# A change to a kernel

A Trainium2 kernel in raw Bass. Each change is traced through the code before it is run; then its result is given, and at the end why.

## The inputs

From the reference program:

~~~python
D_MODEL = 1024
BATCH = 1
SEQ = 256
DEPTH = 2
CTX_LEN = 256
GRID_W = 64
CHUNK = 64
CONV_W = 5
EPS = 1e-6
SSD_HEAD_DIM = 64
SSD_INNER = D_MODEL
SSD_HEADS = SSD_INNER // SSD_HEAD_DIM
SSD_GROUPS = 2
SSD_STATE = 128
SSD_CONV_DIM = SSD_INNER + 2 * SSD_GROUPS * SSD_STATE
GLA_HEADS = 4
GLA_KEY = D_MODEL // 2
GLA_VAL = D_MODEL
GLA_DK = GLA_KEY // GLA_HEADS
GLA_DV = GLA_VAL // GLA_HEADS
GLA_GATE_RANK = 16
GLA_GATE_NORM = 16.0
GDN_DK = 128
GDN_DV = 128
GDN_QK_HEADS = D_MODEL // GDN_DK
GDN_V_HEADS = 2 * GDN_QK_HEADS
GDN_KEY = GDN_QK_HEADS * GDN_DK
GDN_VAL = GDN_V_HEADS * GDN_DV
GDN_CONV_DIM = 2 * GDN_KEY + GDN_VAL
D_FF = ((8 * D_MODEL + 3 * 256 - 1) // (3 * 256)) * 256
EV_SPLITS = (SSD_INNER, SSD_CONV_DIM, SSD_HEADS, SSD_HEADS,
             GLA_KEY, GLA_KEY, GLA_VAL, GLA_VAL, GLA_GATE_RANK, GLA_GATE_RANK)
EV_IN = sum(EV_SPLITS)
EV_OUT = SSD_INNER + GLA_VAL
OD_IN = sum(OD_SPLITS)
OD_OUT = GDN_VAL
~~~

The reference program's inputs, by name, type and shape:

~~~text
x: float32 [1, 256, 1024]
c: float32 [1, 1024]
ctx: float32 [1, 256, 1024]
c_ctx: float32 [1024]
mod_w: float32 [2, 1024, 6144]
mod_b: float32 [2, 6144]
norm_mix: float32 [2, 1024]
norm_ffn: float32 [2, 1024]
ffn_w1: float32 [2, 1024, 2816]
ffn_w3: float32 [2, 1024, 2816]
ffn_w2: float32 [2, 2816, 1024]
ev_w_in: float32 [1, 1024, 5696]
ssd_conv_w: float32 [1, 5, 1536]
ssd_conv_b: float32 [1, 1536]
ssd_dt_bias: float32 [1, 2, 16]
ssd_a_log: float32 [1, 2, 16]
ssd_d: float32 [1, 16]
ssd_norm: float32 [1, 1024]
gla_gate_w: float32 [1, 2, 16, 512]
gla_gate_b: float32 [1, 2, 512]
gla_norm: float32 [1, 256]
ev_w_out: float32 [1, 2048, 1024]
od_w_in: float32 [1, 1024, 6208]
gdn_conv_w: float32 [1, 5, 4096]
gdn_dt_bias: float32 [1, 2, 16]
gdn_a_log: float32 [1, 2, 16]
gdn_norm: float32 [1, 128]
od_w_out: float32 [1, 2048, 1024]
final_norm: float32 [1024]
~~~

## The kernel

This version passes the check below. Parts that the changes do not touch are left out, as marked.

~~~python
from contextlib import ExitStack
import numpy as np
import concourse.bass as bass
from concourse import mybir
P = 128
F32 = mybir.dt.float32
ALU = mybir.AluOpType
ACT = mybir.ActivationFunctionType
AX_X = mybir.AxisListType.X
D = 1024
KC = D // P
CTX = 256
LAT = 256
T = CTX + LAT
TT = T // P
# ... lines 16 to 22 left out
SSD_H = 16
SSD_P = 64
SSD_G = 2
# ... lines 26 to 36 left out
RING = 3
# ... lines 38 to 41 left out
DIRS = (0, 1)
TILE_AT = ((0, 1, 2, 3), (1, 0, 3, 2))
COLS = {}
def _cols():
    at = 0
# ... lines 47 to 53 left out
ROWV = {"dtb0": 0, "alog0": 32, "dskip": 64, "dtb1": 80, "alog1": 112}
NROW = 144
# ... lines 56 to 93 left out
def gdn_masks():
    s = np.arange(64)[:, None]
    x = np.arange(64)[None, :]
    beyond = (s > x, s < x)
# ... lines 98 to 250 left out
def backbone(nc, x_in, w_in, cols_in, rows_in, gate_in, const_in, out):
    plan = make_plan()
    ctx = ExitStack()
    with ctx:
# ... lines 255 to 273 left out
        ws = sb("ws", [P, 9216])
        arena = sb("arena", [P, 20480])
        extra = sb("extra", [P, 3072])
        psum = ctx.enter_context(nc.psum_tensor("psum", [P, 8, 512], F32))
# ... lines 278 to 283 left out
        def area(where, start, *dims):
            n = int(np.prod(dims))
            a = where[:, start:start + n]
            assert start + n <= where.shape[1], (start, dims)
            names = "abcd"[:len(dims)]
            if len(dims) == 1:
                return a
            kw = {names[i]: dims[i] for i in range(len(dims) - 1)}
            return a.rearrange(f"p ({' '.join(names)}) -> p {' '.join(names)}", **kw)
        ident, ones, le, ge, gt, lt = (cm(n) for n in ("ident", "ones", "le", "ge", "gt", "lt"))
        upto_incl = (le, ge)
        beyond = (gt, lt)
        row_bc = small[:, 0:NROW]
# ... lines 297 to 299 left out
        edge = area(small, 256, TT, 96)
        dt = area(small, 640, TT, 32)
        da = area(small, 768, TT, 32)
        tmp128 = area(small, 896, TT, 32)
        raw = area(ws, 0, 2, 2, CTX + 2 * PAD)
        conv = area(ws, 1040, 2, T)
        conv_out = area(ws, 2064, 2, T)
# ... lines 307 to 310 left out
        gate_act = area(ws, 0, 4, T)
        mixT = area(arena, 0, 16, T)
        z0 = area(arena, 0, TT, D)
        x0 = area(arena, 8192, TT, D)
        y0 = area(arena, 12288, TT, D)
# ... lines 316 to 326 stand in the diff
        KEYS_AFTER = 2048
        q0 = area(arena, 4096, TT, GLA_H, P)
        k0 = area(arena, 4096 + KEYS_AFTER, TT, GLA_H, P)
        v0 = area(arena, 8192, TT, D)
# ... lines 331 to 333 left out
        qk = [area(ws, 2048 * i, 8, 2, P) for i in range(3)]
        att0 = area(ws, 6144, 2, 2, P)
        kdec0 = area(ws, 6656, 3, 2 * P)
        st_gla = area(ws, 7424, GLA_H, GLA_DV)
        mod_piece = area(extra, 2048, 512)
        mod1_home = hT[:, :, :].rearrange("p a b -> p (a b)").rearrange("p (a b) -> p a b", a=2)
        k_tok0 = area(extra, 0, TT, 512)
        near = wide[:, 0, 0:2 * NEAR * 32]
        near_sum = wide[:, 1, 0:64].rearrange("p (h c) -> p h c", h=2)
        near_mask = [const[:, CI[f"msk{d}"]:CI[f"msk{d}"] + 2, :].rearrange("p a b -> p (a b)")[:, 0:NEAR * 32] for d in DIRS]
        tile_decay = area(stat, 22, 3, 2)
        gtmp = area(ws, 0, 1024)
        gate = extra[0:2 * RANK + 1, 2048:3072]
# ... lines 347 to 434 left out
        def halves(h):
            return slice(64 * h, 64 * h + 64)
# ... lines 437 to 449 left out
        def tile(d, k):
            return slice(TILE_AT[d][k] * P, (TILE_AT[d][k] + 1) * P)
        def latent_tile(d, k):
            return slice((TILE_AT[d][k] - 2) * P, (TILE_AT[d][k] - 1) * P)
# ... lines 454 to 462 left out
        steps = {e: sem(f"{e}_step") for e in ("act", "dve", "pool")}
        S = {n: sem(n) for n in """
            ab_ln ab_raw beta c_ready decay dt_ln dt_raw edge edge_sums eps_set final_ready gk
# ... lines 466 to 472 stand in the diff
                     for stage in ("xbc", "qkv")}
        s_masks = sem("gdn_masks_loaded")
        s_x = sem("stream_loaded")
# ... lines 476 to 485 left out
            def own(ins, s):
                counts[id(s)] = counts.get(id(s), 0) + 1
                eng.wait_ge(s, counts[id(s)])
            def link(ins):
                own(ins.then_inc(steps, 1), steps)
# ... lines 491 to 495 left out
        def conv_dest(stage, t):
            if stage == "xbc":
                return None if t < 8 else bT[:, t - 8] if t < 10 else cT[:, t - 10]
# ... lines 499 to 514 left out
        def _(sp):
# ... lines 516 to 521 left out
            for n, (ncol, kc, release) in enumerate(plan.blocks):
# ... lines 523 to 541 left out
                if n >= FIRST + RING:
                    kind, value = plan.blocks[n - RING][2]
                    if kind == "rows" and value > LATE:
                        sp.wait_ge(S["mod_rows"], value - LATE)
                    else:
                        sp.wait_ge({"done": s_done, "used": s_used, "rows": S["late_rows"], "z": S["z_done"]}[kind], value)
# ... lines 548 to 552 left out
        def _(pe):
            def mm(o, l, r, start=True, stop=True):
                return nc.tensor.matmul(o, l, r, start=start, stop=stop)
# ... lines 556 to 575 left out
            def late_columns(q):
                pe.wait_ge(S["late_copied"], q + 1)
                if q > 0:
                    pe.wait_ge(S["late_taken"], q)
# ... lines 580 to 630 left out
            def first_values(jj):
                ids, first = plan.stages["v0"][0]
                w = slot(ids[0], CB, KC)
                if jj == 0:
                    block_ready(ids[0])
                    bank_free(first)
                    pe.wait_ge(S["z_taken"], 7)
                for c in range(KC):
                    last = mm(psum[:, first % 4, jj * CB:(jj + 1) * CB], hT[:, c, jj * P:(jj + 1) * P], w[:, c, :],
                              start=(c == 0), stop=(c == KC - 1))
                if jj == 1:
                    last.then_inc(s_done, 1)
# ... lines 643 to 726 left out
            def norm_sum(tag, c):
                lo = NORMS[tag][2] * CTX
                pe.wait_ge(S["square"], NORM_AT[tag][0] * KC + c + 1)
                mm(psum[:, 5, lo:T], ones, wide[:, c % 2, lo:T], start=(c == 0), stop=(c == KC - 1)).then_inc(S["square_used"], 1)
# ... lines 731 to 784 left out
            def turn_dt():
                pe.wait_ge(S["dt_copied"], 1)
                pe.wait_ge(conv_sems["xbc"]["tr_taken"], 10)
                for j in range(TT):
                    last = mm(psum[:, 7, j * 32:(j + 1) * 32], dtT[:, j * P:(j + 1) * P], ident[32:64, 32:64])
# ... lines 790 to 812 left out
            def gdn_edges():
                pe.wait_ge(S["decay"], 2)
# ... lines 815 to 817 left out
                    mm(psum[:, 4, 64 * ty:64 * ty + 64], g_incl[ty], a)
                    mm(psum[:, 4, 128 + 64 * ty:192 + 64 * ty], g_beyond[ty], a)
                for h in range(2):
                    last = mm(psum[:, 5 + h, 0:128], ones[halves(h), :], das[halves(h)].rearrange("p a b -> p (a b)"))
# ... lines 822 to 832 stand in the diff
                g, f, bank = fill // 2, fill % 2, 2 + fill % 2
                block = plan.stages["z0"][g][0][0]
                w = slot(block, CB, KC)
                if sub == 0:
                    if f == 0:
                        block_ready(block)
                    if fill >= 2:
                        pe.wait_ge(S["z_taken"], fill - 1)
                j = 2 * f + sub // 2
                for c in range(sub % 2 * 4, sub % 2 * 4 + 4):
                    last = mm(psum[:, bank, sub // 2 * CB:(sub // 2 + 1) * CB], hT[:, c, j * P:(j + 1) * P], w[:, c, :],
                              start=(c == 0), stop=(c == KC - 1))
                if sub == 3:
                    last.then_inc(S["z_done"], 1)
# ... lines 847 to 897 stand in the diff
                    if MIX_AT[tag][0] + t - 1 > 0:
                        pe.wait_ge(S["mixed"], MIX_AT[tag][0] + t - 1)
                    for j in range(toks):
# ... lines 901 to 903 left out
                        last = nc.tensor.transpose(o, src[:, j, t * P:(t + 1) * P], ident)
                    last.then_inc(S["mix_transposed"], 1)
            def gates(j):
                if j > 0:
                    pe.wait_ge(S["gk"], j)
                for d in DIRS:
                    last = mm(psum[:, 4 + d, :], glT[:, j * P:(j + 1) * P], gate[:, d * 512:(d + 1) * 512])
                last.then_inc(S["gk_raw"], 1)
            def key_tokens(h):
                if h - 1 > 0:
                    pe.wait_ge(S["k_tok"], h - 1)
                for j in range(TT):
                    last = nc.tensor.transpose(psum[:, 6 + h % 2, j * P:(j + 1) * P], k0[:, j, h], ident)
                last.then_inc(S["k_tr"], 1)
            def gla():
                pe.wait_ge(s_levels, 16)
                pe.wait_ge(S["late_taken"], LATE)
# ... lines 921 to 939 left out
                def scores(p):
                    d, k, h0, j = pair_at(p)
                    pe.wait_ge(S["gla_qk"], p + 1)
                    if p > 0:
                        pe.wait_ge(S["gla_masked"], p)
                        pe.wait_ge(S["gla_far"], p)
                    for hh in range(2):
                        for b in range(NEAR):
                            for i in range(4):
                                at = slice(32 * i, 32 * i + 32)
                                o = psum[at, 0, (NEAR * hh + b) * 32:(NEAR * hh + b + 1) * 32]
                                if b < NEAR - 1:
                                    mm(o, qk[p % 3][:, b, hh, at], qk[p % 3][:, b, hh, at])
                                else:
                                    mm(o, k0[:, j, h0 + hh, at], q0[:, j, h0 + hh, at])
                        x5, x6 = qk[p % 3][:, 5, hh], qk[p % 3][:, 6, hh]
                        far = 256 * d + P * hh
                        for i in range(2):
                            s, t = 64 * i + 32 * d, 64 * i + 32 * (1 - d)
                            mm(psum[s:s + 32, 1, far + t:far + t + 32], x5[:, s:s + 32], x5[:, t:t + 32])
                        s, t = 64 * d, 64 * (1 - d)
                        last = mm(psum[s:s + 64, 1, far + t:far + t + 64], x6[:, s:s + 64], x6[:, t:t + 64])
                    last.then_inc(S["gla_scores"], 1)
                def outputs(p):
                    d, k, h0, j = pair_at(p)
# ... lines 965 to 993 left out
            def l2_sums(p):
                for i in (2 * p, 2 * p + 1):
# ... lines 996 to 998 left out
                    mm(psum[:, 4 + i % 2, l2_span(i)], ones, wide[:, i % 2, l2_span(i)]).then_inc(S["l2_sum"], 1)
# ... lines 1000 to 1014 left out
            def gdn():
                def item(b, nl):
# ... lines 1017 to 1045 left out
                    for q in range(4):
                        hq = 4 * (t % 2) + q
# ... lines 1048 to 1200 left out
            mm(psum[:, 7, 0:NROW], ones[0:1, :], rows[0:1, :]).then_inc(S["rows_spread"], 1)
            pe.wait_ge(S["c_ready"], 1)
            modulation0()
            conv_stage("xbc")
            small0()
            for g in range(4):
                gemm("qk0", g, lambda c: hT[:, c, :], KC)
# ... lines 1208 to 1214 stand in the diff
                if g == 1:
                    pe.wait_ge(S["ssd_y"], 16)
                gemm_tok("v0", g, (0, 1, 2, 3), 1 if g == 0 else 0)
            pe.wait_ge(S["gk"], TT)
            between("v0", 3)
            transpose_mix("ssd", y0, 8, TT)
# ... lines 1221 to 1244 left out
        def _(act):
            link, own = in_order(act, steps["act"])
            def f(o, i, func, **kw):
                return nc.scalar.activation(o, i, func, **kw)
            def load_tables(n):
                nc.scalar.add_instruction(mybir.InstLoadActFuncSet(name=nc.get_next_instruction_name(), ins=[], outs=[], act_func_set_id=n))
            def mod_copy(q):
                b = out_of("mod0", q)
                act.wait_ge(s_done, b + 1)
                f(mod_row[:, q * 512:(q + 1) * 512], psum[:, b % 4, :], ACT.Copy).then_inc(s_drained[b % 4], 1)
                act.wait_ge(s_drained[b % 4], b // 4 + 1)
            def late_copy(q):
# ... lines 1257 to 1259 left out
                own(f(late_row, psum[:, 4, :], ACT.Copy).then_inc(S["late_copied"], 1), S["late_copied"])
            def mod1_copy(q, bank):
# ... lines 1262 to 1264 left out
                own(f(mod_piece, psum[:, bank, :], ACT.Copy).then_inc(S["mod_copied"], 1), S["mod_copied"])
            def norm(tag):
# ... lines 1267 to 1272 left out
                for c in range(KC):
                    if n > 0:
                        drained(act, out_of(NORM_OF[tag], c // 2, c % 2))
                    if n * KC + c - 1 > 0:
                        act.wait_ge(S["square_used"], n * KC + c - 1)
                    own(f(wide[:, c % 2, lo:T], xT[:, c, lo:T], ACT.Square).then_inc(S["square"], 1), S["square"])
                    if tag == "mix0" and c % 2 == 1:
                        mod_copy(c // 2)
                act.wait_ge(S["square_used"], (n + 1) * KC)
                link(f(wide[:, 2, lo:T], psum[:, 5, lo:T], ACT.Ln, scale=1.0 / D, bias=eps_col[:, 0:1]))
                own(f(wide[:, 2, lo:T], wide[:, 2, lo:T], ACT.Exp, scale=-0.5).then_inc(S["rs"], 1), S["rs"])
                if tag == "fin":
                    return
                for c in range(KC):
                    for s in range(s_lo, 2):
                        h = hT[:, c, seg(s)]
                        act.wait_ge(S["scaled"], h_before + c * (2 - s_lo) + s - s_lo + 1)
                        own(f(h, h, ACT.Identity, bias=mod[:, i, 24 * which + c, s:s + 1]).then_inc(S["h_ready"], 1), S["h_ready"])
            def conv_stage(stage):
                C = conv_sems[stage]
                n_tiles = CONVS[stage]["tiles"]
                def activate(t):
                    n = transposed(stage, t)
                    sl = span(stage, t)
# ... lines 1297 to 1302 left out
                    if stage == "qkv":
                        o = (dest if t < 8 else dest[:, sl]).rearrange("p (s h b l) -> p s h b l", h=2, b=2, l=64)
                        a = conv[:, t % 2, sl].rearrange("p (s b l) -> p s b l", b=4, l=64)
                        f(o[:, :, 0], a[:, :, 0:4:3, :], ACT.Silu)
                        own(f(o[:, :, 1], a[:, :, 1:3, :], ACT.Silu).then_inc(C["silu"], 1), C["silu"])
                    else:
                        own(f(dest[:, sl], conv[:, t % 2, sl], ACT.Silu).then_inc(C["silu"], 1), C["silu"])
                for t in range(n_tiles):
# ... lines 1311 to 1317 left out
                    f(raw[:, t % 2, s0:s1, PAD:PAD + CTX], psum[:, b % 4, s0 * CTX:T].rearrange("p (s t) -> p s t", t=CTX), ACT.Copy).then_inc(s_drained[b % 4], 1)
# ... lines 1319 to 1329 left out
                activate(n_tiles - 1)
            def log1p_exp_neg_abs(o, i, s):
                link(f(o, i, ACT.Abs))
                link(f(o, o, ACT.Exp, scale=-1.0))
# ... lines 1334 to 1340 stand in the diff
                own(f(z0[:, 2 * f_:2 * f_ + 2, g * CB:(g + 1) * CB], psum[:, 2 + fill % 2, :].rearrange("p (a b) -> p a b", a=2),
# ... lines 1342 to 1354 stand in the diff
                own(ins.then_inc(S["z_ready"], 1), S["z_ready"])
                gate_logs(0)
                act.wait_ge(S["summed"], 1)
                for j in range(TT):
                    for g in range(SSD_G):
                        link(f(ws[:, 2048:2560], y0[:, j, g * 512:(g + 1) * 512], ACT.Square, accum_out=stat[:, j * 2 + g:j * 2 + g + 1]))
                link(f(stat[:, 0:8], stat[:, 0:8], ACT.Ln, scale=1.0 / 512, bias=eps_col[:, 0:1]))
                own(f(stat[:, 0:8], stat[:, 0:8], ACT.Exp, scale=-0.5).then_inc(S["mix_rs"], 1), S["mix_rs"])
# ... lines 1363 to 1367 left out
            def mixed(tag, n_tiles, at, scale, dest, width):
                for t in range(n_tiles):
                    act.wait_ge(S["mix_transposed"], MIX_AT[tag][0] + t + 1)
                    own(f(dest[:, at + t, :], psum[:, 6 + t % 2, 0:width], ACT.Copy, scale=scale(t)).then_inc(S["mixed"], 1), S["mixed"])
            def keys_and_queries():
                for t in range(8):
# ... lines 1374 to 1377 left out
                    f(q0[:, :, t] if t < 4 else k0[:, :, t - 4], psum[:, b % 4, :].rearrange("p (a b) -> p a b", b=P),
                      ACT.Copy, scale=GLA_DK ** -0.5 if t < 4 else 1.0).then_inc(s_drained[b % 4], 1)
                    act.wait_ge(s_drained[b % 4], b // 4 + 1)
            def gla():
                for stage, dest, func in (("v0", v0, ACT.Copy), ("r0", r0, ACT.Silu)):
# ... lines 1383 to 1395 left out
                def square_sums(p):
                    act.wait_ge(S["gla_taken"], p + 1)
                    d, k, h0, j = pair_at(p)
# ... lines 1399 to 1412 left out
                def far_copy(p):
# ... lines 1414 to 1417 left out
                    own(f(att0[:, p % 2].rearrange("p a b -> p (a b)"), psum[:, 1, 256 * d:256 * d + 256], ACT.Copy).then_inc(S["gla_far"], 1), S["gla_far"])
# ... lines 1419 to 1445 left out
                own(f(stat[:, 0:16], stat[:, 0:16], ACT.Exp, scale=-0.5).then_inc(S["mix_rs"], 1), S["mix_rs"])
# ... lines 1447 to 1467 left out
            def l2_scales(first):
# ... lines 1469 to 1471 left out
                own(f(r, r, ACT.Exp, scale=-0.5, bias=eps_col[:, 1:2] if first else 0.0).then_inc(S["l2_rs"], 1), S["l2_rs"])
            def gdn_edges():
# ... lines 1474 to 1476 left out
                own(f(spare[:, 640:768], psum[:, 6, 0:128], ACT.Exp).then_inc(S["edge"], 1), S["edge"])
            def gdn():
# ... lines 1479 to 1489 left out
                def z_copies(b):
                    for hf in range(2):
                        act.wait_ge(G["z"], 2 * b + hf + 1)
                        own(f(wide[:, 1 + hf, :], psum[:, half_bank(b, hf), :], ACT.Copy).then_inc(G["z_copied"], 1), G["z_copied"])
# ... lines 1494 to 1514 left out
                def key_rows(h):
                    act.wait_ge(S["k_tr1"], h + 1)
                    own(f(k_tok1[:, :, h * P:(h + 1) * P], psum[:, 6 + h % 2, :].rearrange("p (a b) -> p a b", a=TT),
                          ACT.Copy).then_inc(S["k_tok1"], 1), S["k_tok1"])
# ... lines 1519 to 1565 left out
                def head_scales(first, end):
                    link(f(stat[:, first:end], stat[:, first:end], ACT.Ln, scale=1.0 / GDN_DV, bias=eps_col[:, 0:1]))
                    own(f(stat[:, first:end], stat[:, first:end], ACT.Exp, scale=-0.5).then_inc(S["mix_rs"], 1), S["mix_rs"])
# ... lines 1569 to 1626 left out
            for i in range(2):
# ... lines 1628 to 1631 left out
                f(dtT[:, half], psum[32:64, b % 4, 0:CTX], ACT.Copy).then_inc(s_drained[b % 4], 1)
                act.wait_ge(s_drained[b % 4], b // 4 + 1)
            own(f(stat[:, 0:1], stat[:, 0:1], ACT.Copy).then_inc(S["gl_ready"], 1), S["gl_ready"])
            own(f(stat[:, 1:2], stat[:, 1:2], ACT.Copy).then_inc(S["dt_copied"], 1), S["dt_copied"])
# ... lines 1636 to 1652 left out
        def _(dve):
            link, own = in_order(dve, steps["dve"])
            V = nc.vector
            def tt(o, a, b, op):
                return V.tensor_tensor(o, a, b, op)
            def stt(o, a, sc, b, op0, op1):
                return V.scalar_tensor_tensor(out=o, in0=a, scalar=sc, in1=b, op0=op0, op1=op1)
            def ts(o, a, s1, s2, op0, op1=None):
                return V.tensor_scalar(o, a, s1, s2, op0, op1) if op1 else V.tensor_scalar(o, a, s1, None, op0)
            def copy(o, a):
                return V.tensor_copy(o, a)
            def bc(a, axis, n):
                sh = list(a.shape)
                sh.insert(axis, n)
                return a.unsqueeze(axis).to_broadcast(sh)
# ... lines 1668 to 1676 left out
            def late_taken(q):
                at = 4 * (MOD_FIRST + q)
                dve.wait_ge(S["late_columns"], q + 1)
                own(tt(mod[:, 0, at:at + 4], psum[:, 5, 0:8].rearrange("p (a b) -> p a b", b=2),
                       bc(cl("mod_b", at, 4), 2, 2), ALU.add).then_inc(S["late_taken"], 1), S["late_taken"])
            def mod1_taken(q):
                dve.wait_ge(S["mod_columns"], q + 2)
                own(tt(mod[:, 1, 4 * q:4 * q + 4], psum[:, 7, 0:8].rearrange("p (a b) -> p a b", b=2),
                       bc(cl("mod_b", 48 + 4 * q, 4), 2, 2), ALU.add).then_inc(S["mod_taken"], 1), S["mod_taken"])
            def norm(tag):
                i, which, s_lo = NORMS[tag]
                dve.wait_ge(S["rs"], NORM_AT[tag][0] + 1)
                for c in range(KC):
                    for s in range(s_lo, 2):
                        x, r, h = xT[:, c, seg(s)], wide[:, 2, seg(s)], hT[:, c, seg(s)]
                        if tag == "fin":
                            own(stt(x, x, cl("final", c), r, ALU.mult, ALU.mult).then_inc(S["final_ready"], 1), S["final_ready"])
# ... lines 1694 to 1697 left out
                        own(stt(h, x, gain[:, i, which, c, s:s + 1], r, ALU.mult, ALU.mult).then_inc(S["scaled"], 1), S["scaled"])
            def l2_scaled(p):
                for i in range(p, p + 8):
                    a = l2_src(i)
                    own(tt(a, a, l2_rs(i), ALU.mult).then_inc(S["l2_mul"], 1), S["l2_mul"])
# ... lines 1703 to 1706 left out
            def conv_stage(stage):
# ... lines 1708 to 1720 left out
                own(V.memset(ws[:, 0:1040], 0.0).then_inc(C["padded"], 1), C["padded"])
                for t in range(info["tiles"]):
# ... lines 1723 to 1727 left out
                    for k in range(TAPS):
                        a = raw[:, t % 2, s0:s1, k:k + CTX]
                        wk = cl(info["w"], t * TAPS + k)
                        if k == 0 and stage == "xbc":
                            link(ts(o, a, wk, cl("conv_b0", t), ALU.mult, ALU.add))
                        elif k == 0:
                            link(ts(o, a, wk, None, ALU.mult))
                        else:
                            ins = stt(o, a, wk, o, ALU.mult, ALU.add)
# ... lines 1737 to 1742 left out
                    if stage == "qkv" and t == 6:
                        dve.wait_ge(S["edge"], 2)
                        own(ts(neg_eg, eg, -1.0, None, ALU.mult).then_inc(S["neg_eg"], 1), S["neg_eg"])
# ... lines 1746 to 1748 left out
                        dve.wait_ge(S["l2_rs"], 1)
                        l2_scaled(0)
                    if stage == "xbc" and t in (6, 9):
                        late_taken(t // 9)
# ... lines 1753 to 1803 stand in the diff
                gate_taken(0)
                dve.wait_ge(S["mix_rs"], 1)
                group_rs = area(stat, 0, TT, SSD_G)
                for t in range(8):
                    y = y0[:, :, t * P:(t + 1) * P]
                    own(tt(y, y, bc(group_rs[:, :, t // 4], 2, P), ALU.mult).then_inc(S["merged"], 1), S["merged"])
            def gate_taken(j):
                dve.wait_ge(S["gk_ln"], j + 1)
                own(stt(gk[:, j], psum[:, 4:6, :], 0.0, gtmp.rearrange("p (a b) -> p a b", a=2), ALU.min, ALU.subtract).then_inc(S["gk"], 1), S["gk"])
            def gla():
                for j in range(1, TT):
                    gate_taken(j)
                for h in range(GLA_H):
                    dve.wait_ge(S["k_tr"], h + 1)
                    own(copy(k_tok0[:, :, h * P:(h + 1) * P], psum[:, 6 + h % 2, :].rearrange("p (a b) -> p a b", a=TT)).then_inc(S["k_tok"], 1), S["k_tok"])
                    if h in (0, 2):
                        late_taken(5 + h // 2)
                late_taken(7)
                ffn_gain(0)
                def weigh(p):
                    d, k, h0, j = pair_at(p)
                    dve.wait_ge(S["gla_exp"], LEVEL_UNITS * p + 4)
                    e = qk[p % 3]
                    low = (k0, q0)[d][:, j, h0:h0 + 2].rearrange("p h t -> p (h t)")
                    to_high = (-KEYS_AFTER, KEYS_AFTER)[d]
                    link(copy(tile_decay[:, p % 3], e[:, LEV, :, (P - 1, 0)[d]]))
                    for b in range(LEV):
# ... lines 1831 to 1833 left out
                        tt(o, o, src, ALU.mult)
                    own(tt(e[:, LEV], e[:, LEV], q0[:, j, h0:h0 + 2], ALU.mult).then_inc(S["gla_qk"], 1), S["gla_qk"])
                def taken(p):
                    d, k, h0, j = pair_at(p)
# ... lines 1838 to 1850 left out
                def attention(p):
                    d, k, h0, j = pair_at(p)
                    dve.wait_ge(S["gla_scores"], p + 1)
                    own(tt(near.rearrange("p (h c) -> p h c", h=2), psum[:, 0, 0:2 * NEAR * 32].rearrange("p (h c) -> p h c", h=2),
                           bc(near_mask[d], 1, 2), ALU.mult).then_inc(S["gla_masked"], 1), S["gla_masked"])
                    if p > 0:
                        dve.wait_ge(S["gla_att"], p)
                    own(V.tensor_reduce(near_sum, near.rearrange("p (h l c) -> p h c l", h=2, c=32), AX_X, ALU.add).then_inc(S["gla_near"], 1), S["gla_near"])
                    kd = kdec0[:, p % 3]
                    dve.wait_ge(S["gla_exp"], LEVEL_UNITS * (p + 1))
                    own(tt(kd, kd, k_tok0[:, j, h0 * P:(h0 + 2) * P], ALU.mult).then_inc(S["gla_kdec"], 1), S["gla_kdec"])
# ... lines 1862 to 1864 left out
                own(V.memset(psum[:, 1, :], 0.0).then_inc(S["gla_zeroed"], 1), S["gla_zeroed"])
# ... lines 1866 to 1902 left out
            def ffn(i):
                lo = i * CTX
                for g in range(D_FF // CB):
                    for ff in range(2):
# ... lines 1907 to 1910 left out
                        tt(hidden[:, t, lo:T], gate_act[:, t % 4, lo:T], psum[:, b % 4, lo:T], ALU.mult).then_inc(s_drained[b % 4], 1)
                        dve.wait_ge(s_drained[b % 4], b // 4 + 1)
                        own(ts(stat[:, 31:32], stat[:, 31:32], 0.0, None, ALU.mult).then_inc(S["hidden"], 1), S["hidden"])
                residual(f"dn{i}", i, 1)
            def gdn():
# ... lines 1916 to 1941 left out
                def from_lanes(b):
# ... lines 1943 to 1949 left out
                    own(V.transpose(base_r.rearrange("p m c -> p c m"), lane_r.rearrange("p r c -> p c r")).then_inc(G["r_out"], 1), G["r_out"])
# ... lines 1951 to 1984 left out
                def collect(i):
# ... lines 1986 to 1991 left out
                    own(tt(o, o, psum[:, BO, :], ALU.add).then_inc(G["o_taken"], 1), G["o_taken"])
# ... lines 1993 to 2028 left out
            own(V.memset(psum[:, 0:5, :], 0.0).then_inc(S["banks_zeroed"], 1), S["banks_zeroed"])
            link(V.memset(eps_col[:, 0:1], EPS))
            own(V.memset(eps_col[:, 1:2], float(np.log(GDN_DK ** -0.5))).then_inc(S["eps_set"], 1), S["eps_set"])
            link(V.memset(stat, 1.0))
            dve.wait_ge(S["rows_spread"], 1)
            own(copy(row_bc, psum[:, 7, 0:NROW]).then_inc(S["rows_copied"], 1), S["rows_copied"])
# ... lines 2035 to 2040 left out
            own(tt(dt, psum[:, 7, 0:128].rearrange("p (a b) -> p a b", a=TT), bc(row_bc[:, 0:32], 1, TT), ALU.add).then_inc(S["dt_raw"], 1), S["dt_raw"])
            dve.wait_ge(S["dt_ln"], 1)
            link(stt(dt, dt, 0.0, tmp128, ALU.max, ALU.add))
            own(stt(da, dt, -1.0, bc(a_exp[:, 0:32], 1, TT), ALU.mult, ALU.mult).then_inc(S["decay"], 1), S["decay"])
# ... lines 2045 to 2053 left out
            for ty in range(2):
                for h in range(2):
                    d, rows = h ^ ty, halves(h)
                    tt(das[rows, 4 * ty:4 * ty + 4], ps[rows, :, 16 * d:16 * d + 16],
                       bc(row_bc[rows, ROWV["dtb1"] + 16 * d:ROWV["dtb1"] + 16 * d + 16], 1, TT), ALU.add)
# ... lines 2059 to 2063 left out
            link(stt(das, das, 0.0, te, ALU.max, ALU.add))
            for ty in range(2):
                for h in range(2):
                    d, rows = h ^ ty, halves(h)
                    a = das[rows, 4 * ty:4 * ty + 4]
                    ins = stt(a, a, -1.0, bc(a_exp[rows, 32 + 16 * d:48 + 16 * d], 1, TT), ALU.mult, ALU.mult)
            own(ins.then_inc(S["decay"], 1), S["decay"])
            dve.wait_ge(S["beta"], 1)
            own(V.transpose(b_lane.rearrange("p a b -> p (a b)"), beta.rearrange("p a b -> p (a b)")).then_inc(S["beta_lanes"], 1), S["beta_lanes"])
# ... lines 2073 to 2081 left out
        def _(pool):
            link, own = in_order(pool, steps["pool"])
            G_ = nc.gpsimd
            def tt(o, a, b):
                return G_.tensor_tensor(o, a, b, ALU.mult)
            def bc(a, axis, n):
                sh = list(a.shape)
                sh.insert(axis, n)
                return a.unsqueeze(axis).to_broadcast(sh)
# ... lines 2091 to 2101 stand in the diff
                    if b > 0:
                        pool.wait_ge(G["r_out"], b)
                    if b == 2:
                        pool.wait_ge(s_done, out_of("z1", 7) + 1)
                    link(G_.memset(lane_r_flat(b), 0.0))
                    own(G_.tensor_copy(lane_r_flat(b)[:, 0:1024:33], b_lane[:, 2 * ty + s]).then_inc(G["r_init"], 1), G["r_init"])
                def item(b, nl):
# ... lines 2109 to 2115 left out
                    own(tt(wide[:, n % 2, :].rearrange("p (u y) -> p u y", y=64), bc(das[:, e0 + t // 2, v:v + 8], 2, 64),
                           bc((g_span if nl < 4 else g_upto)[ty], 1, 8)).then_inc(G["dec"], 1), G["dec"])
                def mask(b, nl):
# ... lines 2119 to 2121 left out
                    for i in range(2):
                        a = att_half(b, t, i).rearrange("p (u c) -> p u c", c=64)
                        ins = tt(a, a, bc(g_upto[ty], 1, 4))
# ... lines 2125 to 2148 left out
            pool.wait_ge(S["edge"], 2)
# ... lines 2150 to 2166 left out
~~~

## The check

Each version is built for the chip and then run in the instruction-level simulator with its race detector on. The run must end, and the outputs must be finite and agree with the reference within bounds. A version can fail by a data race, a semaphore race, a deadlock, NaN or inf, wrong values, a read of memory that it has not written, or a refusal by the build. The simulator fills memory that was never written with NaN and refuses most reads of bytes that still belong to an earlier tile.

## Change 1, to the kernel above

~~~diff
--- before.py
+++ after.py
@@ -316,11 +316,14 @@
         bT = area(arena, 16384, SSD_G, T)
         cT = area(arena, 17408, SSD_G, T)
         b_tok = area(arena, 18432, TT, SSD_G * P)
-        g_mask = area(ws, 0, 2, SSD_G, TT, P)
+        g_bc = area(ws, 0, SSD_G, TT, P)
+        dt_of = area(ws, 1024, 2, 4, P)
         g_decay = area(ws, 2048, 2, 4, P)
         e_seg = area(ws, 3072, 2, 4, P)
         p_seg = area(ws, 4096, 2, 4, P)
-        xdt = [area(w, at, SSD_H, SSD_P) for w, at in ((ws, 5120), (extra, 0))]
+        bc_diag = area(ws, 5120, TT, SSD_G)
+        skip = area(ws, 5136, TT, SSD_H)
+        dt_diff = area(ws, 5200, TT, SSD_H)
         xw = [area(w, at, SSD_H, SSD_P) for w, at in ((ws, 6144), (extra, 1024))]
         ytmp = area(ws, 7168, 512)
         st0 = area(ws, 8192, SSD_G, 512)
@@ -466,7 +469,7 @@
             gk_ln gk_raw gl_ready gla_att gla_exp gla_far gla_kdec gla_lv gla_masked gla_near gla_out
             gla_qk gla_scores gla_taken gla_zeroed h_ready hidden k_copied k_tok k_tok1 k_tr k_tr1 l2_ln l2_mul l2_rs
             l2_sq l2_sum merged mix_rs mix_transposed mixed banks_zeroed mod_columns mod_copied mod_rows mod_taken mod1_used rows_copied rows_spread rs scaled
-            square square_used ssd_bc ssd_diag ssd_exp ssd_masked ssd_p ssd_pair ssd_r ssd_seg ssd_x ssd_y
+            square square_used ssd_bc ssd_bc_copied ssd_diag ssd_diff ssd_dt ssd_exp ssd_p ssd_pair ssd_r ssd_seg ssd_summed ssd_x ssd_y
             dt_copied dt_turned late_rows late_copied late_columns late_taken summed neg_eg beta_lanes inv_zeroed z_done z_taken z_ready
             """.split()}
         conv_sems = {stage: {n: sem(f"{n}_{stage}") for n in "conv padded silu tr tr_taken".split()}
@@ -822,11 +825,11 @@
                 last.then_inc(S["edge_sums"], 1)
             def edges(layer):
                 pe.wait_ge(S["decay"], layer + 1)
-                for j in range(TT):
+                for kind, sums in enumerate((beyond, upto_incl)):
                     for d in DIRS:
-                        mm(psum[:, 4, j * 96 + d * 16:j * 96 + d * 16 + 16], beyond[d], da[:, j, d * 16:d * 16 + 16])
-                        mm(psum[:, 4, j * 96 + 32 + d * 16:j * 96 + 48 + d * 16], upto_incl[d], da[:, j, d * 16:d * 16 + 16])
-                    last = mm(psum[:, 4, j * 96 + 64:j * 96 + 96], ones, da[:, j, :])
+                        at = 128 * kind + 64 * d
+                        mm(psum[:, 4, at:at + 64], sums[d], da[:, :, d * 16:d * 16 + 16])
+                last = mm(psum[:, 4, 256:384], ones, da.rearrange("p j (d h) -> p d j h", d=2))
                 last.then_inc(S["edge_sums"], 1)
             def z0_part(n):
                 fill, sub = n // 4, n % 4
@@ -847,51 +850,56 @@
             def ssd():
                 late_columns(4)
                 edges(0)
-                pe.wait_ge(S["late_taken"], 5)
-                for g in range(SSD_G):
-                    for j in range(TT):
-                        last = mm(psum[:, 5 + g, j * P:(j + 1) * P], bT[:, g, j * P:(j + 1) * P], cT[:, g, j * P:(j + 1) * P])
-                last.then_inc(S["ssd_bc"], 1)
                 for g in (2, 3):
                     for i in range(2):
                         drained(pe, out_of("qk0", g, i))
+                for g in range(SSD_G):
+                    for j in range(TT):
+                        last = mm(psum[:, g, j * P:(j + 1) * P], bT[:, g, j * P:(j + 1) * P], cT[:, g, j * P:(j + 1) * P])
+                last.then_inc(S["ssd_bc"], 1)
                 z0_part(0)
                 z0_part(1)
-                pe.wait_ge(S["ssd_masked"], 4)
                 pe.wait_ge(S["edge"], 1)
-                def decay(u):
-                    pe.wait_ge(S["ssd_r"], u + 1)
-                    if u - 1 > 0:
-                        pe.wait_ge(S["ssd_exp"], u - 1)
-                    mm(psum[:, 4 + u % 2, :], beyond[u // 16], g_decay[:, u % 2].rearrange("p a b -> p (a b)")).then_inc(S["ssd_seg"], 1)
+                pe.wait_ge(S["late_taken"], 5)
+                def decay(w):
+                    if w > 1:
+                        pe.wait_ge(S["ssd_exp"], w - 1)
+                    for d in DIRS:
+                        u = 2 * w + d
+                        pe.wait_ge(S["ssd_r"], u + 1)
+                        mm(psum[:, 4 + w % 2, :], beyond[d], g_decay[:, d].rearrange("p a b -> p (a b)"),
+                           start=(d == 0), stop=(d == 1)).then_inc(S["ssd_seg"], 1)
                 decay(0)
-                for u in range(32):
-                    if u + 1 < 32:
-                        decay(u + 1)
-                    if u + 2 < 32:
-                        z0_part(u + 2)
-                    else:
-                        first_values(u - 30)
-                    d, k, g, hq = u // 16, u // 4 % 4, u // 2 % 2, u % 2
-                    j, m = TILE_AT[d][k], u // 4
-                    v = u // 2
-                    pe.wait_ge(S["ssd_p"], u + 1)
-                    if hq == 0:
-                        if v - 1 > 0:
-                            pe.wait_ge(S["ssd_y"], v - 1)
-                        pe.wait_ge(S["ssd_x"], m + 1)
+                for w in range(16):
+                    if w + 1 < 16:
+                        decay(w + 1)
+                    for n in (2 * w + 2, 2 * w + 3):
+                        if n < 32:
+                            z0_part(n)
+                        else:
+                            first_values(n - 32)
+                    jd, gd, hq = w // 4, w // 2 % 2, w % 2
+                    pe.wait_ge(S["ssd_p"], w + 1)
+                    if w == 0:
+                        pe.wait_ge(S["ssd_bc_copied"], 2)
+                    if hq == 0 and w >= 4:
+                        pe.wait_ge(S["ssd_summed"], w // 2 - 1)
                     for i in range(4):
                         h = hq * 4 + i
-                        last = mm(psum[:, 6 + v % 2, h * 64:(h + 1) * 64], p_seg[:, u % 2, i], xdt[m % 2][:, g * 8 + h])
+                        at = (gd * 8 + h) * SSD_P
+                        last = mm(psum[:, 6 + w // 2 % 2, h * 64:(h + 1) * 64], p_seg[:, w % 2, i], x0[:, jd, at:at + SSD_P])
                     last.then_inc(S["ssd_diag"], 1)
-                    if hq == 1:
-                        if v > 0:
-                            pe.wait_ge(S["ssd_y"], v)
-                        if k > 0:
-                            mm(psum[:, 1, :], cT[:, g, j * P:(j + 1) * P], st0[:, g])
+                    d, k, g = w // 8, w // 2 % 4, w % 2
+                    j, m = TILE_AT[d][k], 3 * d + k
+                    if w > 0:
+                        pe.wait_ge(S["ssd_y"], w)
+                    if k > 0:
+                        last = mm(psum[:, 1, :], cT[:, g, j * P:(j + 1) * P], st0[:, g])
+                    if k < 3:
+                        pe.wait_ge(S["ssd_x"], m + 1)
                         last = mm(psum[:, 0, :], b_tok[:, j, g * P:(g + 1) * P],
                                   xw[m % 2][:, g * 8:(g + 1) * 8].rearrange("p a b -> p (a b)"))
-                        last.then_inc(S["ssd_pair"], 1)
+                    last.then_inc(S["ssd_pair"], 1)
             def transpose_mix(tag, src, n_tiles, toks, first=0):
                 for t in range(first, n_tiles):
                     pe.wait_ge(S["merged"], MIX_AT[tag][1] + t // MIX_AT[tag][2] + 1)
@@ -1208,7 +1216,7 @@
             ssd()
             pe.wait_ge(s_gate, 16)
             pe.wait_ge(S["gl_ready"], 1)
-            pe.wait_ge(S["ssd_exp"], 32)
+            pe.wait_ge(S["ssd_exp"], 16)
             pe.wait_ge(S["z_taken"], 8)
             for g in range(4):
                 gates(g)
@@ -1334,7 +1342,8 @@
                 own(f(o, o, ACT.Ln, bias=1.0).then_inc(s, 1), s)
             def edges(layer):
                 act.wait_ge(S["edge_sums"], layer + 1)
-                own(f(edge[:, :, :], psum[:, 4, 0:TT * 96].rearrange("p (a b) -> p a b", a=TT), ACT.Exp).then_inc(S["edge"], 1), S["edge"])
+                own(f(edge.rearrange("p a (k b) -> p a k b", k=6), psum[:, 4, 0:TT * 96].rearrange("p (k a b) -> p a k b", k=6, a=TT),
+                      ACT.Exp).then_inc(S["edge"], 1), S["edge"])
             def z_copy(fill):
                 act.wait_ge(S["z_done"], fill + 1)
                 g, f_ = fill // 2, fill % 2
@@ -1342,13 +1351,22 @@
                       ACT.Copy).then_inc(S["z_taken"], 1), S["z_taken"])
             def ssd():
                 edges(0)
-                for u in range(32):
-                    act.wait_ge(S["ssd_seg"], u + 1)
-                    if u - 1 > 0:
-                        act.wait_ge(S["ssd_p"], u - 1)
-                    own(f(e_seg[:, u % 2], psum[:, 4 + u % 2, :].rearrange("p (a b) -> p a b", a=4), ACT.Exp).then_inc(S["ssd_exp"], 1), S["ssd_exp"])
-                    if u % 4 == 3:
-                        z_copy(u // 4)
+                act.wait_ge(S["ssd_bc"], 1)
+                for g in range(SSD_G):
+                    own(f(g_bc[:, g], psum[:, g, :].rearrange("p (a b) -> p a b", a=TT), ACT.Copy).then_inc(S["ssd_bc_copied"], 1), S["ssd_bc_copied"])
+                act.wait_ge(S["ssd_diff"], 1)
+                for w in range(16):
+                    j, h0 = w // 4, w % 4 * 4
+                    if w > 1:
+                        act.wait_ge(S["ssd_p"], w - 1)
+                    for i in range(4):
+                        h = h0 + i
+                        ins = f(dt_of[:, w % 2, i], le, ACT.Identity, scale=dt_diff[:, j, h:h + 1], bias=dt[:, j, 16 + h:17 + h])
+                    own(ins.then_inc(S["ssd_dt"], 1), S["ssd_dt"])
+                    act.wait_ge(S["ssd_seg"], 2 * w + 2)
+                    own(f(e_seg[:, w % 2], psum[:, 4 + w % 2, :].rearrange("p (a b) -> p a b", a=4), ACT.Exp).then_inc(S["ssd_exp"], 1), S["ssd_exp"])
+                    if w % 2 == 1:
+                        z_copy(w // 2)
                 for i in range(2):
                     z = z0[:, 2 * i:2 * i + 2]
                     ins = f(z, z, ACT.Silu)
@@ -1753,51 +1771,74 @@
                 evac(info["tiles"] - 2)
                 evac(info["tiles"] - 1)
             def ssd():
-                for h in range(SSD_H):
-                    sl = slice(h * SSD_P, (h + 1) * SSD_P)
-                    link(ts(y0[:, :, sl], x0[:, :, sl], row_bc[:, ROWV["dskip"] + h:ROWV["dskip"] + h + 1], None, ALU.mult))
                 for q in (3, 4):
                     late_taken(q)
-                dve.wait_ge(S["ssd_bc"], 1)
-                for g in range(SSD_G):
-                    for d in DIRS:
-                        own(tt(g_mask[:, d, g], psum[:, 5 + g, :].rearrange("p (a b) -> p a b", a=TT), bc(upto_incl[d], 1, TT), ALU.mult).then_inc(S["ssd_masked"], 1), S["ssd_masked"])
+                own(tt(dt_diff, dt[:, :, 0:16], dt[:, :, 16:32], ALU.subtract).then_inc(S["ssd_diff"], 1), S["ssd_diff"])
                 dve.wait_ge(S["edge"], 1)
+                link(tt(edge[:, :, 0:32], edge[:, :, 0:32], dt, ALU.mult))
+                def per_head(a):
+                    return a.rearrange("p (h c) -> p h c", c=SSD_P)
                 def inputs(m):
-                    d, k = m // 4, m % 4
+                    d, k = m // 3, m % 3
                     j = TILE_AT[d][k]
-                    xj = x0[:, j].rearrange("p (h c) -> p h c", c=SSD_P)
-                    link(tt(xdt[m % 2], xj, bc(dt[:, j, d * 16:d * 16 + 16], 2, SSD_P), ALU.mult))
-                    own(tt(xw[m % 2], xdt[m % 2], bc(edge[:, j, d * 16:d * 16 + 16], 2, SSD_P), ALU.mult).then_inc(S["ssd_x"], 1), S["ssd_x"])
+                    own(tt(xw[m % 2], per_head(x0[:, j]), bc(edge[:, j, d * 16:d * 16 + 16], 2, SSD_P), ALU.mult).then_inc(S["ssd_x"], 1), S["ssd_x"])
+                def skips():
+                    for g in range(SSD_G):
+                        link(tt(ytmp.rearrange("p (a b) -> p a b", a=TT), g_bc[:, g], bc(ident, 1, TT), ALU.mult))
+                        link(V.tensor_reduce(bc_diag[:, :, g], ytmp.rearrange("p (a b) -> p a b", a=TT), AX_X, ALU.add))
+                    link(tt(skip.rearrange("p a (g h) -> p a g h", g=SSD_G), dt[:, :, 16:32].rearrange("p a (g h) -> p a g h", g=SSD_G),
+                            bc(bc_diag, 3, 8), ALU.mult))
+                    link(tt(skip, skip, bc(row_bc[:, ROWV["dskip"]:ROWV["dskip"] + SSD_H], 1, TT), ALU.add))
+                def skipped(j):
+                    link(tt(per_head(y0[:, j]), per_head(x0[:, j]), bc(skip[:, j], 2, SSD_P), ALU.mult))
+                def scores(w):
+                    j, g = w // 4, w // 2 % 2
+                    dve.wait_ge(S["ssd_exp"], w + 1)
+                    if w > 1:
+                        dve.wait_ge(S["ssd_diag"], w - 1)
+                    link(tt(p_seg[:, w % 2], e_seg[:, w % 2], bc(g_bc[:, g, j], 1, 4), ALU.mult))
+                    dve.wait_ge(S["ssd_dt"], w + 1)
+                    own(tt(p_seg[:, w % 2], p_seg[:, w % 2], dt_of[:, w % 2], ALU.mult).then_inc(S["ssd_p"], 1), S["ssd_p"])
+                def add_diag(q):
+                    j, g = q // 2, q % 2
+                    y = y0[:, j, g * 512:(g + 1) * 512]
+                    dve.wait_ge(S["ssd_diag"], 2 * q + 2)
+                    own(tt(y, y, psum[:, 6 + q % 2, :], ALU.add).then_inc(S["ssd_summed"], 1), S["ssd_summed"])
                 def accumulate(v):
                     d, k, g = v // 8, v // 2 % 4, v % 2
                     j = TILE_AT[d][k]
                     y = y0[:, j, g * 512:(g + 1) * 512]
                     dve.wait_ge(S["ssd_pair"], v + 1)
-                    def per_head(a):
-                        return a.rearrange("p (h c) -> p h c", c=SSD_P)
-                    if k > 0:
-                        link(tt(per_head(ytmp), per_head(psum[:, 1, :]),
-                           bc(edge[:, j, 32 + d * 16 + g * 8:40 + d * 16 + g * 8], 2, SSD_P), ALU.mult))
-                        link(tt(y, y, ytmp, ALU.add))
-                    link(tt(y, y, psum[:, 6 + v % 2, :], ALU.add))
                     if k == 0:
                         own(copy(st0[:, g], psum[:, 0, :]).then_inc(S["ssd_y"], 1), S["ssd_y"])
-                    else:
-                        link(tt(per_head(st0[:, g]), per_head(st0[:, g]),
-                           bc(edge[:, j, 64 + d * 16 + g * 8:72 + d * 16 + g * 8], 2, SSD_P), ALU.mult))
-                        own(tt(st0[:, g], st0[:, g], psum[:, 0, :], ALU.add).then_inc(S["ssd_y"], 1), S["ssd_y"])
+                        return
+                    link(tt(per_head(ytmp), per_head(psum[:, 1, :]),
+                       bc(edge[:, j, 32 + d * 16 + g * 8:40 + d * 16 + g * 8], 2, SSD_P), ALU.mult))
+                    if k == 3:
+                        own(tt(y, y, ytmp, ALU.add).then_inc(S["ssd_y"], 1), S["ssd_y"])
+                        return
+                    link(tt(y, y, ytmp, ALU.add))
+                    link(tt(per_head(st0[:, g]), per_head(st0[:, g]),
+                       bc(edge[:, j, 64 + d * 16 + g * 8:72 + d * 16 + g * 8], 2, SSD_P), ALU.mult))
+                    own(tt(st0[:, g], st0[:, g], psum[:, 0, :], ALU.add).then_inc(S["ssd_y"], 1), S["ssd_y"])
                 inputs(0)
-                for u in range(32):
-                    d, k, g, hq = u // 16, u // 4 % 4, u // 2 % 2, u % 2
-                    dve.wait_ge(S["ssd_exp"], u + 1)
-                    if u - 1 > 0:
-                        dve.wait_ge(S["ssd_diag"], u - 1)
-                    own(tt(p_seg[:, u % 2], e_seg[:, u % 2], bc(g_mask[:, d, g, TILE_AT[d][k]], 1, 4), ALU.mult).then_inc(S["ssd_p"], 1), S["ssd_p"])
-                    if u % 2 == 0 and u > 0:
-                        accumulate(u // 2 - 1)
-                    if u % 4 == 1 and u < 28:
-                        inputs(u // 4 + 1)
+                dve.wait_ge(S["ssd_bc_copied"], 2)
+                for w in range(16):
+                    scores(w)
+                    if w == 0:
+                        skips()
+                    elif w <= 2:
+                        skipped(2 * w - 2)
+                        skipped(2 * w - 1)
+                    if w > 0:
+                        accumulate(w - 1)
+                    if w % 2 == 0:
+                        m = w // 2 + 1
+                        if m < 8 and m % 4 < 3:
+                            inputs(m - m // 4)
+                        if w > 0:
+                            add_diag(w // 2 - 1)
+                add_diag(7)
                 accumulate(15)
                 dve.wait_ge(S["z_ready"], 1)
                 own(tt(y0, y0, z0, ALU.mult).then_inc(S["summed"], 1), S["summed"])
@@ -2091,11 +2132,11 @@
             pool.wait_ge(S["decay"], 1)
             pool.wait_ge(conv_sems["xbc"]["tr_taken"], 10)
             for u in range(32):
-                d, k, g, hq = u // 16, u // 4 % 4, u // 2 % 2, u % 2
-                at = d * 16 + g * 8 + hq * 4
-                if u - 1 > 0:
+                w, d = u // 2, u % 2
+                at = d * 16 + w % 4 * 4
+                if u > 1:
                     pool.wait_ge(S["ssd_seg"], u - 1)
-                own(tt(g_decay[:, u % 2], bc(da[:, TILE_AT[d][k], at:at + 4], 2, P), bc(upto_incl[d], 1, 4)).then_inc(S["ssd_r"], 1), S["ssd_r"])
+                own(tt(g_decay[:, d], bc(da[:, w // 4, at:at + 4], 2, P), bc(upto_incl[d], 1, 4)).then_inc(S["ssd_r"], 1), S["ssd_r"])
             def gdn():
                 def lanes_init(b):
                     s, ty, e0 = batch(b)
~~~

### Trace

1. Hunks in order.
 - Areas: `g_mask` and `xdt` go. New in `ws`: `g_bc` 0..1024, `dt_of` 1024..2048, `bc_diag` 5120..5128, `skip` 5136..5200, `dt_diff` 5200..5264.
 - Semaphores: `ssd_masked` out; `ssd_bc_copied`, `ssd_diff`, `ssd_dt`, `ssd_summed` in.
 - PE `edges`: bank 4 layout becomes kind, direction, tile, head.
 - PE `ssd`: B·C products move from banks 5, 6 to 0, 1; both directions share one decay group; 16 trips instead of 32; moving operand is `x0`.
 - PE tail: `ssd_exp` 32 becomes 16.
 - ACT: permuted edge copy, `g_bc` copies, `dt_of`, 16 exps.
 - DVE: skip term, scores, `add_diag`, `accumulate`, six `inputs`.
 - Pool: `g_decay[:, d]`, new order.

2. Arithmetic of the merged decay. `mm(..., beyond[d], g_decay[:, d])` gives, for d=0, the sum of da over s<r<=t, and for d=1 over t<=r<s. Each vanishes on the other's triangle and both vanish at s=t, so the accumulated group is right everywhere and its exp is 1 on the diagonal. `dt_of` = le·(dt0−dt1)+dt1 is dt0 for s<=t and dt1 for s>t. The backward diagonal term dt1·G[s,s]·x is then missing. It returns through `skips`: `g_bc` times `ident` is reduced into `bc_diag`, times dt[16:32], plus dskip. The sum is complete.

3. Edge layout. PSUM column blocks of 64 are k=0..5: beyond d0, d1, upto d0, d1, total d0, d1, each j×16. The ACT copy writes `p a (k b)` with k=6, so `edge[:, j, 0:32]`, `32:64`, `64:96` keep their meaning. DVE multiplies 0:32 by `dt`, so `xw = x0 * edge` equals the old x·dt·decay. The product comes after `dve.wait_ge(S["edge"], 1)`, and `link` waits before `inputs(0)`.

4. Shapes on the PE: `da[:, :, d*16:d*16+16]` is [P,4,16] into 64 columns, and the permuted `da` is [P,2,4,16] into 128. An operand carries a start and step/count pairs, so element counts agree in order (d, j, h). Whether the builder insists on equal shapes is not shown; this stays a small risk. `bc(bc_diag, 3, 8)` gives [P,4,2,8], matching both rearranged neighbours.

5. Banks 0 and 1 for the products: are they free? The four `drained(pe, out_of("qk0", g, i))` for g=2,3 now stand before those matmuls and cover four consecutive outputs, hence all four banks. ACT performs those drains after its xbc Silu calls, so `bT` and `cT` are complete too. Overwriting: bank 0 is next written at w=0, after `pe.wait_ge(S["ssd_bc_copied"], 2)`; bank 1 at w=2. Closed.

6. Banks 4 and 5: `decay(0)` writes bank 4 after `edge` 1, so ACT has read the sums. After `late_columns(4)`, bank 5 is first written by `decay(1)`, after `late_taken` 5. `decay(w)` for w>1 waits `ssd_exp` w−1, the exp of w−2 on the same bank. Start on d=0, stop on d=1, and no other matmul enters that bank between, so the group's bits stand.

7. Pool: u waits `ssd_seg` >= u−1 for u>1; the reader of `g_decay[:, u%2]` was matmul u−2, whose increment makes u−1. ACT waits 2w+2, both matmuls. Only PE increments this semaphore.

8. ACT buffers: `e_seg` and `dt_of` slot w%2 wait `ssd_p` w−1, meaning scores(w−2) finished reading. `ssd_dt` rises on the fourth Identity only; ScalarE is strict FIFO in the Trainium skill's PSUM page, and the last completion stands for the four. `dt_diff` is published by `ssd_diff`, and `dt` was written earlier on DVE.

9. DVE trip by trip. w=0: scores, skips, inputs(1). w=1: scores, skipped(0), skipped(1), accumulate(0), which only copies `st0`. w=2: scores, skipped(2), skipped(3), accumulate(1), inputs(2), add_diag(0). Thus every tile of `y0` is initialised before the first add: add_diag(0) touches tile 0, accumulate(2) at w=3 touches tile 1. Later inputs: w=4 gives m=3, skipped; w=6 gives inputs(3); w=8 inputs(4); w=10 inputs(5); w=12 and 14 none.

10. `xw` reuse: inputs(2) overwrites slot 0 after accumulate(1) waited `ssd_pair` 2, the last reader of m=0. inputs(5) at w=10 overwrites slot 1 after pair 10, the last reader of m=3. PE asks m=3 at w=8 as `ssd_x` 4, already supplied at DVE w=6.

11. Banks 6 and 7: PE at w=4 waits `ssd_summed` 1, given by add_diag(0) at DVE w=2. At w=14 it waits 6, from add_diag(5) at DVE w=12. At DVE w=2 the read of bank 6 stands beside PE writes to bank 7 only. The Trainium skill's rule on keeping two engines out of one bank and quadrant holds here.

12. State: PE waits `ssd_y` w before banks 0 and 1 are rewritten; accumulate(w−1) runs at DVE w after scores(w), and PE waits `ssd_p` w+1 first, so there is no cycle. w=6: k=3, no bank 0 write, the increment sits on the bank 1 matmul, and DVE k=3 reads only bank 1. w=8: k=0, `st0` is replaced by copy. w=15: PE waits `ssd_y` 15 from accumulate(14); then add_diag(7) and accumulate(15) close at 16.

13. Deadlock through z0: part 8 at w=3 waits `z_taken` 1, from ACT w=1 after seg 4, supplied by `decay(1)` at PE w=0. Part 4f+3 is issued at PE w=2f, before `z_copy(f)` at ACT w=2f+1 matters. first_values(0) at w=15 needs `z_taken` 7, from ACT w=13. ACT's `ssd_diff` wait needs DVE `late_taken(4)`, which needs `late_columns(4)`, first on PE. No cycle.

14. Reuse after the loop: `gtmp` (`ws` 0..1024) overlays `g_bc`. PE issues gates(0) only after passing `ssd_p` 16 and `ssd_exp` 16, so the last `g_bc` read is over when ACT gets `gk_raw`. The wait inside `gate_logs` is on a line left out. `v0` overlays `x0`; PE holds the rest of v0 behind `ssd_y` 16, by which time `x0` readers are done.

15. `x0` before PE reads: `turn_dt` waits `tr_taken` 10, and `ssd_p` comes after DVE's evacuations anyhow. `ws` 5120..5264 against lines 307 to 310, left out, cannot be judged; that range was scratch of the same stage before.

16. Weighing: no fault found. Riskiest new access is the PE overwrite of bank 0 while ACT copies the products, closed by `pe.wait_ge(S["ssd_bc_copied"], 2)`. Remaining doubt lies in the multi-dimensional matmul operand and hidden scratch. The forecast is a pass.

Verdict before the run: it passes the check (chance of passing: 85 in 100).

### Result

The version passed the check.

## Why change 1 passed

A near version failed with a data race:

~~~text
PsumBankConflict: PSUM bank conflict (core 0): PE WRITE(psum) and the earlier DVE READ(psum) both use PSUM bank 5, partitions 0-31, and nothing orders them: the earlier instruction is DVE instruction #103 and engine PE is only synchronized with DVE instructions through #102.
Prior Instruction I-11030 : DVE TensorTensor wait:S[late_columns]>=5 out=[dt.float32@mod_sb_set+64:[[192, 128], [1, 8]]] in=[dt.float32@psum_set+2560:[[4096, 128], [1, 8]], dt.float32@cols_sb_set+88:[[395, 128], [1, 4], [0, 2]]] op=AluOpType.add  update:S[late_taken]++1
[cut]
~~~

From that version to this one:

~~~diff
--- before.py
+++ after.py
@@ -861,4 +861,5 @@
                 z0_part(1)
                 pe.wait_ge(S["edge"], 1)
+                pe.wait_ge(S["late_taken"], 5)
                 def decay(w):
                     if w > 1:
~~~

The likeliest place to break is PSUM bank 5. `late_taken` reads `psum[:, 5, 0:8]` on DVE, and `decay(1)` writes the whole of bank 5 on PE. Before the change `pe.wait_ge(S["late_taken"], 5)` stood ahead of the B·C products in banks 5 and 6. These products now go to banks 0 and 1, so the first later writer of bank 5 is `decay(1)`, and the passing version puts the same wait just before `decay(0)`.

Nothing else orders the pair. `decay(1)` skips the `ssd_exp` wait, because `w > 1` is false. Its `ssd_r` counts come from Pool, and `edge` comes from ACT after PE's own sums. The first `ssd_p` wait stands after `decay(1)` in the loop. `late_columns(4)` asks only for `late_taken` 4.

The near version lacks exactly that line. Its message names DVE I-11030, the fifth `late_taken`, reading bank 5, and says PE is synchronized only through DVE #102. The PE writer is cut from the message; it is likely the first matmul of `decay(1)`.

The deciding rule is the PSUM page's: two engines must not touch one bank and quadrant at the same time, so such accesses need a semaphore. The message applies it. The chip was not run.

The trace in hindsight. The forecast was right. Step 6 decided it: after `late_columns(4)`, bank 5 is first written by `decay(1)`, behind `late_taken` 5. It says so in passing, while step 16 calls bank 0 the riskiest access. Step 14 says too much: `if g == 1:` puts the `ssd_y` 16 wait ahead of groups 1 to 3 of v0 only, and the `gemm_tok` call for group 0 stands before it. That does no harm to `x0`, because PE writes PSUM and ACT's `gla` copies into `v0` only after its `ssd` has waited for `summed`. Recounted: `ssd_x` 4 at w=8, `ssd_summed` 6 at w=14, pair 10 before `inputs(5)`, `z_taken` 1 for part 8, all as printed. Step 5's order of drains after Silu and step 14's `gate_logs` wait rest on left-out lines. The result settles step 4's operand shapes and step 15's scratch for this check only.

To carry over. When matmuls move to other PSUM banks, check what a wait that stood before them also guarded: the next writer of the old bank still needs an order after that bank's last reader on another engine.
